# A change to a kernel

A Trainium2 kernel in Tile. Each change is traced through the code before it is run; then its result is given, and at the end why.

## The inputs

From the reference program:

~~~python
D_MODEL = 2048
BATCH = 1
SEQ = 1024
DEPTH = 1
ATT_HEADS = 8
ATT_QK_DIM = 64
ATT_V_DIM = 2 * ATT_QK_DIM
D_ATT = ATT_HEADS * ATT_V_DIM
D_ATT_QK = ATT_HEADS * 2 * ATT_QK_DIM
Q_BLOCK = 128
D_SSM = D_MODEL // 2
SSM_GROUP = 16
SSM_GROUPS = D_SSM // SSM_GROUP
SSM_STATE = 64
DT_MIN = 1e-3
DT_MAX = 1e-1
IN_SIZES = (D_ATT_QK, D_ATT_QK, D_ATT, D_ATT, D_SSM, D_SSM, D_MODEL, D_MODEL)
N_IN = sum(IN_SIZES)
RMS_EPS = 1e-6
kernel_name = "hybrid_diffattn_s5_gated_block"
_drawn_inputs = setup_inputs
def setup_inputs(seed: int = 0) -> dict:
    key = jax.random.key(seed)
    ks = jax.random.split(key, 24)
    f32 = jnp.float32
    L = DEPTH
    def nrm(k, shape, std):
        return jax.random.normal(k, shape, f32) * std
    n_idx = jnp.arange(SSM_STATE, dtype=f32)
    lam_re = -0.5 + nrm(ks[10], (L, SSM_GROUPS, SSM_STATE), 0.01)
    lam_im = math.pi * n_idx[None, None, :] + nrm(ks[11], (L, SSM_GROUPS, SSM_STATE), 0.01)
    log_dt = jax.random.uniform(ks[12], (L, SSM_GROUPS), f32,
                                minval=math.log(DT_MIN), maxval=math.log(DT_MAX))
    return {
        "x": jax.random.normal(ks[0], (BATCH, SEQ, D_MODEL), f32),
        "ln_gain": 1.0 + nrm(ks[1], (L, D_MODEL), 0.02),
        "w_in": nrm(ks[2], (L, D_MODEL, N_IN), D_MODEL ** -0.5),
        "q_norm_gain": 1.0 + nrm(ks[3], (L, ATT_QK_DIM), 0.02),
        "k_norm_gain": 1.0 + nrm(ks[4], (L, ATT_QK_DIM), 0.02),
        "lambda_q1": nrm(ks[5], (L, ATT_QK_DIM), 0.1),
        "lambda_k1": nrm(ks[6], (L, ATT_QK_DIM), 0.1),
        "lambda_q2": nrm(ks[7], (L, ATT_QK_DIM), 0.1),
        "lambda_k2": nrm(ks[8], (L, ATT_QK_DIM), 0.1),
        "subln_gain": 1.0 + nrm(ks[9], (L, ATT_V_DIM), 0.02),
        "ssm_lambda_re": lam_re,
        "ssm_lambda_im": lam_im,
        "ssm_log_dt": log_dt,
        "ssm_b_re": nrm(ks[13], (L, SSM_GROUPS, SSM_STATE, SSM_GROUP), (2.0 * SSM_GROUP) ** -0.5),
        "ssm_b_im": nrm(ks[14], (L, SSM_GROUPS, SSM_STATE, SSM_GROUP), (2.0 * SSM_GROUP) ** -0.5),
        "ssm_c_re": nrm(ks[15], (L, SSM_GROUPS, SSM_GROUP, SSM_STATE), (2.0 * SSM_STATE) ** -0.5),
        "ssm_c_im": nrm(ks[16], (L, SSM_GROUPS, SSM_GROUP, SSM_STATE), (2.0 * SSM_STATE) ** -0.5),
        "ssm_d": 1.0 + nrm(ks[17], (L, D_SSM), 0.1),
        "w_glu": nrm(ks[18], (L, D_SSM, D_SSM), D_SSM ** -0.5),
        "b_glu": nrm(ks[19], (L, D_SSM), 0.01),
        "w_proj_att": nrm(ks[20], (L, D_ATT, D_MODEL), D_ATT ** -0.5),
        "w_proj_ssm": nrm(ks[21], (L, D_SSM, D_MODEL), D_SSM ** -0.5),
        "w_out": nrm(ks[22], (L, D_MODEL, D_MODEL), D_MODEL ** -0.5),
    }
def setup_inputs(seed=0):
    import zlib
    import numpy as np
    out = dict(_drawn_inputs(seed))
    spreads = {}
    factors = {'ln_gain': 4.846,
     'q_norm_gain': 8.0,
     'k_norm_gain': 8.0,
     'lambda_q1': 200.0,
     'lambda_q2': 3.864,
     'lambda_k2': 5.941,
     'subln_gain': 38.651,
     'ssm_lambda_re': 64.0,
     'ssm_lambda_im': 61.696,
     'ssm_log_dt': 62.12,
     'ssm_b_re': 64.0,
     'ssm_b_im': 64.0,
     'ssm_c_re': 64.0,
     'ssm_c_im': 64.0,
     'ssm_d': 4.386,
     'b_glu': 186.821}
    for name, (base, spread) in spreads.items():
        noise = np.random.default_rng([zlib.crc32(name.encode()), seed]).standard_normal(out[name].shape)
        drawn = base * np.exp(spread * noise) if base else spread * noise
        out[name] = __import__('jax').numpy.asarray(drawn.astype(out[name].dtype))
    for name, factor in factors.items():
        out[name] = (out[name] * factor).astype(out[name].dtype)
    return out
~~~

## The kernel

This version passes the check below. Parts that the changes do not touch are left out, as marked.

~~~python
import math
from contextlib import ExitStack
import concourse.bass as bass
import concourse.tile as tile
from concourse import mybir
from concourse._compat import with_exitstack
from concourse.masks import make_identity
F32 = mybir.dt.float32
F32R = mybir.dt.float32r
I32 = mybir.dt.int32
AF = mybir.ActivationFunctionType
ALU = mybir.AluOpType
AX = mybir.AxisListType
PSUM = bass.MemoryType.PSUM
DRAM = bass.MemoryType.DRAM
P = 128
S = 1024
DM = 2048
H = 8
KT = DM // P
NT = S // P
G = 64
CH = 16
NST = 64
TC = 8
NPAIR = G // 2
NP = 1
WT = 512
PRE = 8
TAIL = 8
LAG_T = 2
LAG_V = 4
PEB = 3
ORDER = (4, 0, 5, 1, 6, 2, 7, 3)
def QUOTA(i):
    return 7 if i < 28 else 0 if i < 32 else 6
EPS = 1e-6
LAM_INIT = 0.8 - 0.6 * math.exp(-0.3 * 0)
NEG = -1.0e30
C_LNG = 0
C_GQ = C_LNG + KT
C_GK = C_GQ + 1
C_SUB = C_GK + 1
C_BGLU = C_SUB + 1
C_LRE = C_BGLU + 8
C_LIM = C_LRE + NPAIR
C_LDT = C_LIM + NPAIR
C_D = C_LDT + NPAIR
N_SMALL = C_D + NPAIR
@with_exitstack
def hybrid_block(ctx: ExitStack, tc: tile.TileContext, x_t, x_n, w_t, w_v, w_glu, w_pa, w_ps,
                 w_out, small, lams, ssm_bc, out, dbg=None):
    nc = tc.nc
    V, A, Q, T, D = nc.vector, nc.scalar, nc.gpsimd, nc.tensor, nc.sync
    def after(ins, other):
        tc.add_manual_dep(ins.ins, other.ins.name,
                          mybir.DependencyInfo(mybir.DependencyClass.Sync, mybir.DependencyReason.DATA),
                          reason="order of loads")
    const = ctx.enter_context(tc.tile_pool(name="const", bufs=1))
    dram = ctx.enter_context(tc.tile_pool(name="dram", bufs=1, space=DRAM))
    wpool = ctx.enter_context(tc.tile_pool(name="wpool", bufs=3))
    def split(hi, lo, src, eng=None):
        A.activation(hi, src, AF.Copy)
        (eng or V).tensor_tensor(lo, src, hi.bitcast(F32), ALU.subtract)
    def load_w(src, n, mark=None, eng=None):
        raw = wpool.tile([P, n, WT // n], F32, name="w_raw", tag="w_raw", bufs=2)
        ins = D.dma_start(raw, src)
        if mark is not None:
            after(ins, mark)
        hi = wpool.tile([P, n, WT // n], F32R, name="w_hi", tag="w_hi")
        lo = wpool.tile([P, n, WT // n], F32R, name="w_lo", tag="w_lo")
        split(hi, lo, raw, eng)
        return hi, lo
    def newton_rsqrt(pool, y, v, n):
        s = pool.tile(list(v.shape), F32, name=n + "_s", tag=n + "_s", bufs=1)
        yi = y.bitcast(I32)
        V.tensor_scalar(yi, v.bitcast(I32), 1, None, ALU.arith_shift_right)
        V.tensor_scalar(yi, yi, -1.0, float(0x5F3759DF), ALU.mult, ALU.add)
        for _ in range(4):
            V.tensor_tensor(s, y, y, ALU.mult)
            V.tensor_tensor(s, s, v, ALU.mult)
            V.tensor_scalar(s, s, -0.5, 1.5, ALU.mult, ALU.add)
            V.tensor_tensor(y, y, s, ALU.mult)
    def exact_exp(pool, out_, x, n):
        sh = list(x.shape)
        xc = pool.tile(sh, F32, name=n + "xc")
        kf = pool.tile(sh, F32, name=n + "kf")
        r = pool.tile(sh, F32, name=n + "r")
        p = pool.tile(sh, F32, name=n + "p")
        ki = pool.tile(sh, I32, name=n + "ki")
# ... lines 91 to 106 left out
    def exact_sincos(pool, sn, cs, th, n):
        sh = list(th.shape)
        def new(m):
            return pool.tile(sh, F32, name=n + m)
# ... lines 111 to 151 left out
    def cmul(eng, ore, oim, are, aim, bre, bim, t1, t2):
        eng.tensor_tensor(t1, are, bre, ALU.mult)
        eng.tensor_tensor(t2, aim, bim, ALU.mult)
        eng.tensor_tensor(ore, t1, t2, ALU.subtract)
        eng.tensor_tensor(t1, are, bim, ALU.mult)
        eng.tensor_tensor(t2, aim, bre, ALU.mult)
        eng.tensor_tensor(oim, t1, t2, ALU.add)
    sm = const.tile([P, N_SMALL], F32, name="sm")
    ident = const.tile([P, P], F32, name="ident")
    idr = const.tile([P, P], F32R, name="idr")
    maskr = const.tile([P, P], F32R, name="maskr")
    ones2 = const.tile([P, 2], F32, name="ones2")
    sel = const.tile([P, 160], F32R, name="sel")
    gqk = const.tile([P, 1], F32, name="gqk")
    sub8 = const.tile([P, 1], F32, name="sub8")
    nlam = const.tile([P, 1], F32, name="nlam")
    rstd = const.tile([P, NT], F32, name="rstd")
    d_k = dram.tile([H, P, S], F32, name="d_k")
    d_qs = [dram.tile([H, P, S], F32, name=f"d_q{i}") for i in range(2)]
    d_ks = [dram.tile([H, P, S], F32, name=f"d_k{i}") for i in range(2)]
    d_vs = [dram.tile([S, 1024], F32, name=f"d_v{i}") for i in range(2)]
    d_za = dram.tile([H, P, S], F32, name="d_za")
    d_zs = dram.tile([8, P, S], F32, name="d_zs")
    d_ga = dram.tile([KT, P, S], F32, name="d_ga")
    d_gs = dram.tile([KT, P, S], F32, name="d_gs")
    d_yg = dram.tile([8, P, S], F32, name="d_yg")
    d_ys = dram.tile([8, P, S], F32, name="d_ys")
    d_ps = dram.tile([KT, P, S], F32, name="d_ps")
    d_o = dram.tile([H, P, S], F32, name="d_o")
    d_row = dram.tile([1, S], F32, name="d_row")
    d_rk = dram.tile([16, S], F32, name="d_rk")
    d_f = dram.tile([H, S], F32, name="d_f")
    d_kz = dram.tile([NPAIR, 32, 256], F32, name="d_kz")
# ... lines 185 to 190 left out
    with tc.tile_pool(name="mk", bufs=1) as mk:
        maskt = mk.tile([P, P], F32, name="maskt")
# ... lines 193 to 200 left out
    def act_half(pool, loader):
        ah = [pool.tile([P, 512], F32R, name="ah", tag=f"ah{k}") for k in range(8)]
        al = [pool.tile([P, 512], F32R, name="al", tag=f"al{k}") for k in range(8)]
        for k in range(8):
            loader(k, ah[k], al[k])
        return ah, al
    def run(steps):
        for _ in steps:
            pass
    def proj_steps(src, a, ps, eng=None):
        ah, al = a
        for k in range(8):
            if k % 4 == 0:
                wh, wl = load_w(src[:, k:k + 4], 4, eng=eng)
            for n, (w, b) in enumerate(((wh, ah), (wh, al), (wl, ah))):
                T.matmul(ps, lhsT=w[:, k % 4], rhs=b[k], start=(k == 0 and n == 0), stop=(k == 7 and n == 2))
                yield
    def proj_half(src, a, ps):
        run(proj_steps(src, a, ps))
        return ps
    def ps_tile(t, ct, a, psum, ev, tag, eng=None):
        tk = slice(t * 512, (t + 1) * 512)
        ps = psum.tile([P, 512], F32, name="pc", tag="pc")
        yield from proj_steps(w_ps[ct], a, ps, eng)
        z = ev.tile([P, 512], F32, name="z", tag=tag)
        D.dma_start(z, d_gs[ct, :, tk])
        V.tensor_tensor(z, z, ps, ALU.mult)
        D.dma_start(d_ps[ct, :, tk], z)
    def plain_inputs(src, t, ald):
        tk = slice(t * 512, (t + 1) * 512)
        def ld(k, hi, lo):
            r = ald.tile([P, 512], F32, name="ar", tag="ar")
            D.dma_start(r, src[k, :, tk])
            split(hi, lo, r)
        return ld
    def glu_half(t, act, ald, psum, tag, ev, tags):
# ... lines 237 to 239 left out
        for ct in range(8):
            ps = proj_half(w_glu[ct], a, psum.tile([P, 512], F32, name="pg", tag=tag))
            sg = ev.tile([P, 512], F32, name="sg", tag=tags[1])
            A.activation(sg, ps, AF.Sigmoid, bias=sm[:, C_BGLU + ct:C_BGLU + ct + 1])
            r = ev.tile([P, 512], F32, name="r", tag=tags[0])
            D.dma_start(r, d_yg[ct, :, tk])
            z = ev.tile([P, 512], F32, name="z", tag=tags[2])
# ... lines 247 to 250 left out
    with ExitStack() as pa_ctx:
        hpool = pa_ctx.enter_context(tc.tile_pool(name="hpool", bufs=1))
        hh = [hpool.tile([P, S], F32R, name=f"hh{k}") for k in range(KT)]
        hl = [hpool.tile([P, S], F32R, name=f"hl{k}") for k in range(KT)]
        rbc = hpool.tile([P, S], F32, name="rbc")
        ssm_ctx = ExitStack()
        par = ssm_ctx.enter_context(tc.tile_pool(name="par", bufs=1, side="right"))
        acc = pa_ctx.enter_context(tc.tile_pool(name="acc", bufs=4, space=PSUM))
        sps_ctx = ExitStack()
        sps = sps_ctx.enter_context(tc.tile_pool(name="sps", bufs=1, space=PSUM))
        first = load_w(w_t[8, :, 0:4], 4)
        pw = par.tile([P, 2, NPAIR, 9], F32, name="pw")
        coef = par.tile([P, 2, NPAIR], F32, name="coef")
        r8 = par.tile([P, NPAIR], F32, name="r8")
        elo = par.tile([P, 2, NPAIR, 16], F32, name="elo")
        ehi = par.tile([P, 2, NPAIR, 8], F32, name="ehi")
        idc = par.tile([32, CH], F32, name="idc")
        bd = par.tile([P, NP, 2, 32], F32, name="bd")
        cbh = par.tile([P, NP, 2, 256], F32R, name="cbh")
        cbl = par.tile([P, NP, 2, 256], F32R, name="cbl")
        sst = par.tile([P, 2, NP, P], F32, name="sst")
        stg = pa_ctx.enter_context(tc.tile_pool(name="stg", bufs=2))
        with tc.tile_pool(name="pro", bufs=1) as pro:
            for k in range(KT):
                xr = pro.tile([P, S], F32, name="xr", tag="xr", bufs=4)
# ... lines 276 to 279 left out
            s2 = pro.tile([P, 2, NT], F32, name="s2")
            ss = pro.tile([P, NT], F32, name="ss")
            for t in range(NT):
                for i in range(2):
                    xn = pro.tile([P, S], F32, name="xn", tag="xr", bufs=4)
# ... lines 285 to 289 left out
            rt = sps.tile([NT, P], F32, name="rt", tag="tr", bufs=2)
            T.transpose(rt, rstd, ident)
            rts = pro.tile([NT, P], F32, name="rts")
# ... lines 293 to 295 left out
        def params():
            with tc.tile_pool(name="pro2", bufs=1, side="right") as pro:
                params_(pro)
        def params_(pro):
            lm = pro.tile([P, 4, 64], F32, name="lm")
            D.dma_start(lm, lams.to_broadcast([P, 4, 64]))
            lp = pro.tile([P, 2, 64], F32, name="lp")
            V.tensor_tensor(lp, lm[:, 0:2], lm[:, 2:4], ALU.mult)
            ls = pro.tile([P, 2], F32, name="ls")
            V.tensor_reduce(ls, lp, AX.X, ALU.add)
            le = pro.tile([P, 2], F32, name="le")
# ... lines 307 to 309 left out
            def new(n):
                return pro.tile([P, NPAIR], F32, name=n)
# ... lines 312 to 318 left out
            V.tensor_tensor(th, lim, dt, ALU.mult)
            exact_sincos(pro, sn, cs, th, "sc")
            V.memset(pw[:, 0, :, 0], 1.0)
            V.memset(pw[:, 1, :, 0], 0.0)
            V.tensor_tensor(pw[:, 0, :, 1], mag, cs, ALU.mult)
            V.tensor_tensor(pw[:, 1, :, 1], mag, sn, ALU.mult)
            pt1 = pro.tile([P, NPAIR, 8], F32, name="pt1")
            pt2 = pro.tile([P, NPAIR, 8], F32, name="pt2")
# ... lines 327 to 376 left out
            zz = pro.tile([P, 1, P], F32, name="zz")
# ... lines 378 to 380 left out
        def proj_t(src, pre=None):
            ps = [acc.tile([P, 512], F32, name="acc", tag="acc") for _ in range(2)]
            for k4 in range(0, KT, 4):
                wh, wl = pre if pre is not None and k4 == 0 else load_w(src[:, k4:k4 + 4], 4)
                for j in range(4):
                    k = k4 + j
                    for n, (w, a) in enumerate(((wh, hh), (wh, hl), (wl, hh))):
                        for t in range(2):
                            T.matmul(ps[t], lhsT=w[:, j], rhs=a[k][:, t * 512:(t + 1) * 512],
                                     start=(k == 0 and n == 0), stop=(k == KT - 1 and n == 2))
            return ps
        def ssm_tile(ct, ut):
            unat = sp.tile([P, 8, TC, CH], F32, name="unat", tag="b1")
            utv = ut.rearrange("p (c j) -> p j c", j=TC)
            for b in range(2):
                tp = sps.tile([P, 4, P], F32, name="tp", tag="tr", bufs=2)
                for j in range(4):
                    T.transpose(tp[:, j], utv[:, TC - 1 - (4 * b + j)], ident)
                A.activation(unat[:, :, 4 * b:4 * b + 4, :].rearrange("p g j c -> p j g c"),
                             tp.rearrange("p j (g c) -> p j g c", c=CH), AF.Copy)
            ynat = sp.tile([P, TC, 8, CH], F32, name="ynat", tag="b2")
            for q in range(4):
                ssm_unit(ct, q, unat, ynat)
            yt = sp.tile([P, P, TC], F32, name="yt", tag="b1")
            for b in range(2):
                tp = sps.tile([P, 4, P], F32, name="tp", tag="tr", bufs=2)
                for j in range(4):
                    T.transpose(tp[:, j], ynat[:, 4 * b + j].rearrange("p g c -> p (g c)"), ident)
                A.activation(yt[:, :, 4 * b:4 * b + 4].rearrange("p c j -> p j c"), tp, AF.Copy)
            D.dma_start(d_yg[ct], yt.rearrange("p c j -> p (c j)"))
        def ssm_unit(ct, q, unat, ynat):
            p0 = ct * 4 + q
            pr = slice(p0, p0 + NP)
            tp = sps.tile([P, 2, P], F32, name="tp", tag="tr", bufs=2)
            for g in range(2):
                T.transpose(tp[:, g], unat[:, 2 * q + g].rearrange("p j c -> p (j c)"), ident)
            uh = sp.tile([P, 2, P], F32R, name="uh")
            ul = sp.tile([P, 2, P], F32R, name="ul")
            split(uh, ul, tp)
            bc = sp.tile([P, NP, 4, CH], F32, name="bc")
            D.dma_start(bc, ssm_bc[:, pr])
            bb = sp.tile([P, 2, NP, CH], F32, name="bb")
            s1 = sp.tile([P, NP, 9, CH], F32, name="s1")
            s2 = sp.tile([P, NP, 9, CH], F32, name="s2")
            cf = [coef[:, i, pr].unsqueeze(2).to_broadcast([P, NP, CH]) for i in range(2)]
            cmul(Q, bb[:, 0], bb[:, 1], bc[:, :, 0], bc[:, :, 1], cf[0], cf[1], s1[:, :, 0], s2[:, :, 0])
            bp = sp.tile([P, 2, NP, TC, CH], F32, name="bp", tag="bp")
# ... lines 428 to 430 left out
            ca = sp.tile([P, 2, NP, 9, CH], F32, name="ca")
# ... lines 432 to 448 left out
            tp = sps.tile([P, NP, 2, 2, 64], F32, name="tp", tag="tr", bufs=2)
            for r in range(NP):
                for i in range(2):
                    T.transpose(tp[:, r, :, i], bp[:, i, r].rearrange("p j c -> p (j c)"), ident)
            bh = sp.tile([P, 2, P], F32R, name="bh")
            bl = sp.tile([P, 2, P], F32R, name="bl")
            tpf = tp.rearrange("p r g i n -> p (r g) (i n)")
            split(bh, bl, tpf)
            gp = sps.tile([32, NP, P], F32, name="gp", tag="v")
# ... lines 458 to 461 left out
            gs = sp.tile([32, NP, P], F32, name="gs", tag="f1")
# ... lines 463 to 467 left out
            kr = sp.tile([P, 2, P], F32, name="kr", tag="bp")
# ... lines 469 to 472 left out
            kh = sp.tile([P, 2, P], F32R, name="kh")
            kl = sp.tile([P, 2, P], F32R, name="kl")
            split(kh, kl, kr, Q)
            vp = sps.tile([P, NP, 2, P], F32, name="vp", tag="v")
# ... lines 477 to 481 left out
            vs = sp.tile([P, 2, NP, P], F32, name="vs")
            for g2 in range(2):
                for i in range(2):
                    dst = vs[64 * g2:64 * g2 + 64, i]
                    src = vp[64 * i:64 * i + 64, :, g2]
                    if g2 == i:
                        V.tensor_copy(dst, src)
                    else:
                        A.activation(dst, src, AF.Copy)
            ex = sp.tile([P, 2, NP, 8, 16], F32, name="ex")
            eh = [ehi[:, i, pr].unsqueeze(3).to_broadcast([P, NP, 8, 16]) for i in range(2)]
            el = [elo[:, i, pr].unsqueeze(2).to_broadcast([P, NP, 8, 16]) for i in range(2)]
            e1 = sp.tile([P, NP, 8, 16], F32, name="e1", tag="s1")
            e2 = sp.tile([P, NP, 8, 16], F32, name="e2", tag="s2")
# ... lines 496 to 498 left out
            f1 = sp.tile([P, NP, P], F32, name="f1", tag="f1")
            f2 = sp.tile([P, NP, P], F32, name="f2")
            ro = sp.tile([P, 2, NP, P], F32, name="ro")
# ... lines 502 to 518 left out
            sh = sp.tile([P, 2, NP, P], F32R, name="sh")
            sl = sp.tile([P, 2, NP, P], F32R, name="sl")
            split(sh, sl, sst, Q)
            yp = sps.tile([P, NP, 256], F32, name="yp", tag="y")
# ... lines 523 to 527 left out
                for g2 in range(2):
                    g = 2 * r + g2
                    for m, (u, k) in enumerate(((uh, kh), (uh, kl), (ul, kh))):
                        T.matmul(yp[:, r, g2 * P:(g2 + 1) * P], lhsT=u[:, g], rhs=k[:, g],
                                 start=False, stop=(m == 2), skip_group_check=True)
            ypf = yp.rearrange("p r n -> p (r n)")
            w1 = sp.tile([P, 256], F32, name="w1", tag="ro")
            A.activation(w1, ypf, AF.Square)
            V.tensor_scalar(w1, w1, 0.044715, 1.0, ALU.mult, ALU.add)
            V.tensor_tensor(w1, w1, ypf, ALU.mult)
            A.activation(w1, w1, AF.Sigmoid, scale=2.0 * math.sqrt(2.0 / math.pi))
            V.tensor_tensor(ynat[:, :, 2 * q:2 * q + 2, :].rearrange("p j g c -> p g j c"),
                            w1.rearrange("p (g j c) -> p g j c", g=2, c=CH),
                            yp.rearrange("p r (g j c) -> p (r g) j c", g=2, c=CH), ALU.mult)
        rq = const.tile([P, 16, NT], F32, name="rq")
        nrq = const.tile([P, 16, NT], F32, name="nrq")
        nps = [sps.tile([P, 512], F32, name=f"nps{t}", tag=("v", "y")[t]) for t in range(2)]
        def qk_norms():
            for t in range(2):
                rb = rbc[0:32, t * 512:(t + 1) * 512]
                v = stg.tile([32, 512], F32, name="nv", tag="st")
                y = stg.tile([32, 512], F32, name="ny", tag="sq")
                V.scalar_tensor_tensor(v, nps[t][0:32], 1.0 / 64, rb, ALU.mult, ALU.mult)
                V.tensor_tensor(v, v, rb, ALU.mult)
                V.tensor_scalar(v, v, EPS, None, ALU.add)
                newton_rsqrt(stg, y, v, "nr")
                V.tensor_tensor(y, y, rb, ALU.mult)
                D.dma_start(d_rk[:, t * 512:(t + 1) * 512], y[16:32])
                tp = sps.tile([P, 4, 32], F32, name="rqp", tag="tr", bufs=2)
                for j in range(4):
                    T.transpose(tp[:, j], y[:, j * P:(j + 1) * P], ident[0:32, 0:32])
                V.tensor_copy(rq[:, :, 4 * t:4 * t + 4].rearrange("p a t -> p t a"), tp[:, :, 0:16])
            V.tensor_scalar(nrq, rq, -1.0, None, ALU.mult)
        def norms(src, row, t):
            sq = stg.tile([P, 512], F32, name="sq", tag="sq")
            A.activation(sq, src, AF.Square)
            hi, lo = split_tiles()
            split(hi, lo, sq)
            for n, m in enumerate((hi, lo)):
                T.matmul(nps[t], lhsT=sel[:, 32 - row:160 - row], rhs=m,
                         start=(row == 0 and n == 0), stop=(row == 30 and n == 1), skip_group_check=True)
        def store2(dst, hi, lo):
            for d_, s_ in zip(dst, (hi, lo)):
                D.dma_start(d_, s_.bitcast(F32))
        def split_tiles():
            return (stg.tile([P, 512], F32R, name="sh_", tag="sh_"),
                    stg.tile([P, 512], F32R, name="sl_", tag="sl_", bufs=1))
        def evac_q(ps, h):
            for t in range(2):
                tk = slice(t * 512, (t + 1) * 512)
                hi, lo = split_tiles()
                A.activation(hi, ps[t], AF.Copy, scale=gqk)
                V.scalar_tensor_tensor(lo, ps[t], gqk, hi.bitcast(F32), ALU.mult, ALU.subtract)
                store2([d[h, :, tk] for d in d_qs], hi, lo)
                norms(ps[t], 2 * h, t)
        def evac_k(ps, h):
            for t in range(2):
                st = stg.tile([P, 512], F32, name="st", tag="st")
                A.activation(st, ps[t], AF.Copy)
                D.dma_start(d_k[h, :, t * 512:(t + 1) * 512], st)
                norms(ps[t], 16 + 2 * h, t)
        def norm_k(h):
            for t in range(2):
                tk = slice(t * 512, (t + 1) * 512)
                st = stg.tile([P, 512], F32, name="st", tag="st")
                D.dma_start(st, d_k[h, :, tk])
                rb = stg.tile([P, 512], F32, name="rb", tag="sq")
                for c in range(2):
                    D.dma_start(rb[64 * c:64 * c + 64], d_rk[2 * h + c:2 * h + c + 1, tk].to_broadcast([64, 512]))
                V.tensor_tensor(st, st, rb, ALU.mult)
                hi, lo = split_tiles()
                split(hi, lo, st)
                store2([d[h, :, tk] for d in d_ks], hi, lo)
        def evac_gate(ps, dst, silu):
            for t in range(2):
                st = stg.tile([P, 512], F32, name="st", tag="st")
                sg = stg.tile([P, 512], F32, name="sg", tag="sq")
                V.tensor_tensor(st, ps[t], rbc[:, t * 512:(t + 1) * 512], ALU.mult)
                A.activation(sg, st, AF.Sigmoid)
                if silu:
                    Q.tensor_tensor(st, st, sg, ALU.mult)
                    D.dma_start(dst[:, t * 512:(t + 1) * 512], st)
                else:
                    D.dma_start(dst[:, t * 512:(t + 1) * 512], sg)
        def do_u(ct):
            ps = proj_t(w_t[ct], None)
            ut = sp.tile([P, S], F32, name="ut", tag="b2")
            for t in range(2):
                V.tensor_tensor(ut[:, t * 512:(t + 1) * 512], ps[t], rbc[:, t * 512:(t + 1) * 512], ALU.mult)
            return ut
        rest = []
        for i in range(8):
            rest += [("q", i), ("k", i)]
        rest += [("qn", 0)]
        more = [("zs", i) for i in range(8)] + [("za", i) for i in range(8)]
        more += [("gs", i) for i in range(KT)] + [("ga", i) for i in range(KT)]
        for i, m in enumerate(more):
            rest += [m, ("nk", i)] if i < H else [m]
        def do_rest(todo, pre=None):
            for kind, i in todo:
                if kind == "q":
                    evac_q(proj_t(w_t[8 + i], pre), i)
                    pre = None
                elif kind == "k":
                    evac_k(proj_t(w_t[16 + i]), i)
                elif kind == "qn":
                    qk_norms()
                elif kind == "nk":
                    norm_k(i)
                elif kind == "za":
                    evac_gate(proj_t(w_t[24 + i]), d_za[i], True)
                elif kind == "zs":
                    evac_gate(proj_t(w_t[32 + i]), d_zs[i], True)
                elif kind == "ga":
                    evac_gate(proj_t(w_t[40 + i]), d_ga[i], False)
                else:
                    evac_gate(proj_t(w_t[56 + i]), d_gs[i], False)
        def do_v(vst):
            for cb in range(2):
                for th in range(2):
                    ps = [acc.tile([P, 512], F32, name="acc", tag="acc") for _ in range(4)]
                    for k in range(KT):
                        wh, wl = load_w(w_v[cb, :, k:k + 1], 1)
                        for t in range(4):
                            tt = slice((4 * th + t) * P, (4 * th + t + 1) * P)
                            for n, (a, w) in enumerate(((hh, wh), (hh, wl), (hl, wh))):
                                T.matmul(ps[t], lhsT=a[k][:, tt], rhs=w[:, 0],
                                         start=(k == 0 and n == 0), stop=(k == KT - 1 and n == 2))
                    for t in range(4):
                        tt = 4 * th + t
                        hi, lo = (vst.tile([P, 512], F32R, name=n, tag=n) for n in ("vsh", "vsl"))
                        A.activation(hi, ps[t], AF.Copy, scale=rstd[:, tt:tt + 1])
                        V.scalar_tensor_tensor(lo, ps[t], rstd[:, tt:tt + 1], hi.bitcast(F32), ALU.mult, ALU.subtract)
                        store2([d[tt * P:(tt + 1) * P, cb * 512:(cb + 1) * 512] for d in d_vs], hi, lo)
        do_rest(rest[:3], first)
        params()
        sp = ssm_ctx.enter_context(tc.tile_pool(name="sp", bufs=1, side="right"))
        do_rest(rest[3:17])
        rest = rest[17:]
        for ct in range(8):
            ut = do_u(ct)
            ssm_tile(ct, ut)
            n = 7 if ct < 6 else 5 if ct == 6 else 3
            n = 10 if ct < 1 else 8 if ct < 2 else 5
            do_rest(rest[:n])
            rest = rest[n:]
        ssm_ctx.close()
        sps_ctx.close()
        ac2 = ctx.enter_context(tc.tile_pool(name="ac2", bufs=1, space=PSUM, side="right"))
        with tc.tile_pool(name="vst", bufs=4, side="right") as vst:
            do_v(vst)
        act = ctx.enter_context(tc.tile_pool(name="act", bufs=1, side="right"))
        tags = ("st", "sq", "sh_")
        with tc.tile_pool(name="ald", bufs=2, side="right") as ald:
            glu_half(0, act, ald, acc, "acc", stg, tags)
            do_rest(rest[:4])
            glu_half(1, act, ald, acc, "acc", stg, tags)
            do_rest(rest[4:])
            psa0 = act_half(act, plain_inputs(d_ys, 0, ald))
            with tc.tile_pool(name="acg", bufs=2, space=PSUM, side="right") as acg:
                for ct in range(PRE):
                    run(ps_tile(0, ct, psa0, acg, stg, "st"))
    sums = const.tile([P, H, NT, 2], F32, name="sums")
    ssq = const.tile([P, H, NT], F32, name="ssq")
    ev = ctx.enter_context(tc.tile_pool(name="ev", bufs=2, side="right"))
    with ExitStack() as at:
        kq = at.enter_context(tc.tile_pool(name="kq", bufs=2))
        pex = at.enter_context(tc.tile_pool(name="pex", bufs=2))
        wtp = at.enter_context(tc.tile_pool(name="wtp", bufs=1))
        osp = at.enter_context(tc.tile_pool(name="osp", bufs=2))
        tiny = at.enter_context(tc.tile_pool(name="tiny", bufs=6))
        ssp = at.enter_context(tc.tile_pool(name="ssp", bufs=2, space=PSUM))
        tps = at.enter_context(tc.tile_pool(name="tps", bufs=1, space=PSUM))
        marks = {}
        def load_head(h):
            def load(dst, src):
                ins = D.dma_start(dst.bitcast(F32), src)
                if h == 1:
                    after(ins, marks[0])
            qs, kh, kl = [], [], []
            for c in range(2):
                rows = slice(64 * c, 64 * c + 64)
                q_, k1, k2 = (kq.tile([P, S], F32R, name=n, tag=f"{n}{c}") for n in ("qs", "kh", "kl"))
                for e in range(2):
                    load(q_[64 * e:64 * e + 64], d_qs[e][h, rows])
                    load(k1[64 * e:64 * e + 64], d_ks[0][h, rows])
                    load(k2[64 * e:64 * e + 64], d_ks[1][h, rows])
                qs.append(q_)
                kh.append(k1)
                kl.append(k2)
            vs = [kq.tile([P, NT, P], F32R, name=n, tag=n) for n in ("vh", "vl")]
            for v_, d_ in zip(vs, d_vs):
                load(v_, d_[:, h * P:(h + 1) * P].rearrange("(t p) c -> p t c", p=P))
            return qs, kh, kl, vs
        def weights(h, tt, ld):
            qs, kh, kl, _ = ld
            w = (tt + 1) * P
            pc = [pex.tile([P, S], F32, name="pe", tag=f"pe{c}", bufs=PEB - c) for c in range(2)]
            su = tiny.tile([P, 2], F32, name="su", tag="su")
            mx = tiny.tile([P, 2], F32, name="mx", tag="mx")
            if w <= 512:
                both = ssp.tile([P, 2, 512], F32, name="s2", tag="s")
                sc = [both[:, c] for c in range(2)]
            for c in range(2):
                if w > 512:
                    one = ssp.tile([P, S], F32, name="s", tag="s")
                    sc = [one, one]
                for b in range(0, w, 512):
                    n = min(512, w - b)
                    for m, kk in enumerate((kh[c], kl[c])):
                        T.matmul(sc[c][:, b:b + n], lhsT=qs[c][:, tt * P:(tt + 1) * P],
                                 rhs=kk[:, b:b + n], start=(m == 0), stop=(m == 1 and b + n < w),
                                 skip_group_check=True)
                T.matmul(sc[c][:, w - P:w], lhsT=idr, rhs=maskr, start=False, stop=True,
                         skip_group_check=True)
                V.tensor_scalar(pc[c][:, 0:w], sc[c][:, 0:w], nrq[:, 2 * h + c, tt:tt + 1], None,
                                ALU.mult, ALU.min, accum_out=mx[:, c:c + 1])
                ins = A.activation(pc[c][:, 0:w], pc[c][:, 0:w], AF.Exp, bias=mx[:, c:c + 1],
                                   scale=-1.0, accum_out=su[:, c:c + 1])
                marks.setdefault(0, ins)
            rs = sums[:, h, tt]
            V.reciprocal(rs, su)
            rr = tiny.tile([P, 1], F32, name="rr", tag="rr")
            V.scalar_tensor_tensor(rr, rs[:, 1:2], su[:, 0:1], nlam, ALU.mult, ALU.mult)
            V.scalar_tensor_tensor(pc[0][:, 0:w], pc[1][:, 0:w], rr, pc[0][:, 0:w], ALU.mult, ALU.add)
            return pc[0]
        def transpose_w(tt, w, wt):
            t = tt % 4
            for j0 in range(0, tt + 1, 4):
                n = min(4, tt + 1 - j0)
                tp = tps.tile([P, 4, P], F32, name="tp", tag="tp", bufs=2)
                for j in range(n):
                    T.transpose(tp[:, j], w[:, (j0 + j) * P:(j0 + j + 1) * P], ident)
                split(wt[0][:, j0:j0 + n, t * P:(t + 1) * P], wt[1][:, j0:j0 + n, t * P:(t + 1) * P],
                      tp[:, 0:n])
        def values(h, qb, wt, ld):
            nk = 4 * qb + 4
            vh, vl = ld[3]
            wth, wtl = wt
            op = tps.tile([P, 512], F32, name="op", tag="op")
            for j in range(nk):
                q0 = max(0, j - 4 * qb) * P
                for m, (v_, w_) in enumerate(((vh, wth), (vh, wtl), (vl, wth))):
                    T.matmul(op[:, q0:], lhsT=v_[:, j], rhs=w_[:, j, q0:],
                             start=(j == 0 and m == 0), stop=(j == nk - 1 and m == 2),
                             skip_group_check=True)
            tk = slice(qb * 512, (qb + 1) * 512)
            os_ = osp.tile([P, 512], F32, name="os", tag="os")
            A.activation(os_, op, AF.Copy, scale=sub8)
            za = osp.tile([P, 512], F32, name="oz", tag="oz", bufs=1)
            D.dma_start(za, d_za[h, :, tk])
            sq = osp.tile([P, 512], F32, name="osq", tag="osq", bufs=1)
            A.activation(sq, op, AF.Square)
            Q.tensor_tensor(os_, os_, za, ALU.mult)
            D.dma_start(d_o[h, :, tk], os_)
            return sq
        def sums_of(h, qb, sq):
            sm_ = tps.tile([P, 4, 2], F32, name="osm", tag="tp", bufs=2)
            for t in range(4):
                T.matmul(sm_[:, t], lhsT=sq[:, t * P:(t + 1) * P], rhs=ones2, start=True, stop=True)
            V.tensor_copy(ssq[:, h, 4 * qb:4 * qb + 4], sm_[:, :, 0])
        late = []
        def put(i, f):
            late.append((i, f))
            late.sort(key=lambda a: a[0])
        def drain(i):
            while late and late[0][0] <= i:
                late.pop(0)[1]()
        def filler():
            for ct in range(PRE, KT):
                yield from ps_tile(0, ct, psa0, ac2, ev, "z", Q)
            psa.append(act_half(act, plain_inputs(d_ys, 1, ev)))
            for ct in range(KT - TAIL):
                yield from ps_tile(1, ct, psa[0], ac2, ev, "z", Q)
        psa = []
        fill = filler()
        def feed(n):
            for _ in range(n):
                next(fill, None)
        with tc.manual_schedule(engines={T.engine}):
            for h in range(H):
                ld = load_head(h)
                wts = [[wtp.tile([P, 4 * qb + 4, 512], F32R, name=n, tag=f"{n}{qb}") for n in ("wth", "wtl")]
                       for qb in range(2)]
                for n, tt in enumerate(ORDER):
                    i = h * NT + n
                    qb = tt // 4
                    w = weights(h, tt, ld)
                    q = QUOTA(i)
                    feed(q - q // 2)
                    put(i + LAG_T, lambda a=(tt, w, wts[qb]): transpose_w(*a))
                    if tt % 4 == 3:
                        def vals(i=i, h=h, qb=qb, wt=wts[qb], ld=ld):
                            sq = values(h, qb, wt, ld)
                            put(i + LAG_V + 1, lambda: sums_of(h, qb, sq))
                        put(i + LAG_V, vals)
                    drain(i)
                    feed(q // 2)
            feed(1000)
            drain(1000)
        fr = tiny.tile([P, H, NT], F32, name="fr", tag="fr", bufs=1)
        V.tensor_scalar(ssq, ssq, 1.0 / P, None, ALU.mult)
        V.tensor_tensor(ssq, ssq, sums[:, :, :, 0], ALU.mult)
        V.tensor_tensor(ssq, ssq, sums[:, :, :, 0], ALU.mult)
        V.tensor_scalar(ssq, ssq, EPS, None, ALU.add)
        newton_rsqrt(tiny, fr, ssq, "fr")
        V.tensor_tensor(fr, fr, sums[:, :, :, 0], ALU.mult)
        fp = tps.tile([64, P], F32, name="fp", tag="tp", bufs=2)
        T.transpose(fp, fr.rearrange("p h t -> p (h t)"), ident)
        fs = tiny.tile([64, P], F32, name="fs", tag="fs", bufs=1)
        V.tensor_copy(fs, fp)
        D.dma_start(d_f.rearrange("h (t p) -> (h t) p", p=P), fs)
    mg = ctx.enter_context(tc.tile_pool(name="mg", bufs=1))
    po = ctx.enter_context(tc.tile_pool(name="po", bufs=5, space=PSUM))
    ac3 = ctx.enter_context(tc.tile_pool(name="ac3", bufs=2, space=PSUM))
    prp = ctx.enter_context(tc.tile_pool(name="prp", bufs=3))
    def pa_inputs(t, pool):
        tk = slice(t * 512, (t + 1) * 512)
        def ld(k, hi, lo):
            r = prp.tile([P, 512], F32, name="pr", tag="pr")
            D.dma_start(r, d_o[k, :, tk])
            f = prp.tile([P, 512], F32, name="pf", tag="pf")
            D.dma_start(f, d_f[k:k + 1, tk].to_broadcast([P, 512]))
            V.tensor_tensor(r, r, f, ALU.mult)
            split(hi, lo, r)
        return act_half(pool, ld)
    halves = [pa_inputs(0, mg)]
    for ct in range(KT - TAIL, KT):
        run(ps_tile(1, ct, psa[0], ac2, ev, "z"))
    halves.append(pa_inputs(1, act))
    for t in range(2):
        tk = slice(t * 512, (t + 1) * 512)
        mh, ml = [], []
        for ct in range(KT):
            ps = proj_half(w_pa[ct], halves[t], ac3.tile([P, 512], F32, name="pc", tag="pc"))
            z = ev.tile([P, 512], F32, name="z", tag="z")
            D.dma_start(z, d_ga[ct, :, tk])
            r = ev.tile([P, 512], F32, name="r", tag="r")
            D.dma_start(r, d_ps[ct, :, tk])
            V.tensor_tensor(z, z, ps, ALU.mult)
            V.tensor_tensor(r, r, z, ALU.add)
            mh.append(mg.tile([P, 512], F32R, name="mh", tag=f"mh{ct}"))
            ml.append(mg.tile([P, 512], F32R, name="ml", tag=f"ml{ct}"))
            split(mh[ct], ml[ct], r)
        for cb in range(4):
            ps = [po.tile([P, 512], F32, name="o", tag="o") for _ in range(4)]
            for k in range(KT):
                wh, wl = load_w(w_out[cb, :, k:k + 1], 1)
                for i in range(4):
                    tt = slice(i * P, (i + 1) * P)
                    for n, (a, w) in enumerate(((mh, wh), (mh, wl), (ml, wh))):
                        T.matmul(ps[i], lhsT=a[k][:, tt], rhs=w[:, 0],
                                 start=(k == 0 and n == 0), stop=(k == KT - 1 and n == 2))
            for i in range(4):
                tt = slice((4 * t + i) * P, (4 * t + i + 1) * P)
                r = ev.tile([P, 512], F32, name="r", tag="r")
                D.dma_start(r, x_n[tt, cb * 512:(cb + 1) * 512])
                V.tensor_tensor(r, r, ps[i], ALU.add)
                D.dma_start(out[tt, cb * 512:(cb + 1) * 512], r)
    if dbg is not None:
        loc = locals()
        for k, ap in dbg.items():
            D.dma_start(ap, loc[k])
def layout(np, inputs):
    f = {k: np.asarray(v) for k, v in inputs.items()}
    def rep(a):
        return np.concatenate([a, a], axis=0)
    x = f["x"][0]
    w = f["w_in"][0]
    d = {}
    d["x_t"] = x.T.reshape(KT, P, S).transpose(1, 0, 2)
    d["x_n"] = x
    cols = np.concatenate([w[:, 4096:5120], w[:, 0:1024], w[:, 1024:2048], w[:, 3072:4096],
                           w[:, 5120:6144], w[:, 6144:8192], w[:, 8192:10240]], axis=1)
    def tiles(m):
        k, n = m.shape
        return m.reshape(k // P, P, n // P, P).transpose(2, 1, 0, 3)
    def wide(m):
        k, n = m.shape
        return m.reshape(k // P, P, n // 512, 512).transpose(2, 1, 0, 3)
    d["w_t"] = tiles(cols)
    d["w_v"] = wide(w[:, 2048:3072])
    d["w_glu"] = tiles(f["w_glu"][0])
    d["w_pa"] = tiles(f["w_proj_att"][0])
    d["w_ps"] = tiles(f["w_proj_ssm"][0])
    d["w_out"] = wide(f["w_out"][0])
    def pairs(a):
        a = a.reshape((NPAIR, 2, NST) + a.shape[2:])
        a = np.moveaxis(a, 0, 2)
        return a.reshape((P,) + a.shape[2:])
    ldt = np.repeat(f["ssm_log_dt"][0][:, None], NST, axis=1)
    dd = f["ssm_d"][0].reshape(NPAIR, 32).T
    dd = np.concatenate([dd, dd, dd, dd], axis=0)
    d["small"] = np.concatenate([
        f["ln_gain"][0].reshape(KT, P).T, rep(f["q_norm_gain"][0][:, None]),
        rep(f["k_norm_gain"][0][:, None]), f["subln_gain"][0][:, None],
        f["b_glu"][0].reshape(8, P).T, pairs(f["ssm_lambda_re"][0]), pairs(f["ssm_lambda_im"][0]),
        pairs(ldt), dd], axis=1)
    d["lams"] = np.stack([f["lambda_q1"][0], f["lambda_q2"][0], f["lambda_k1"][0], f["lambda_k2"][0]])[None]
    d["ssm_bc"] = np.stack([
        pairs(f["ssm_b_re"][0]), pairs(f["ssm_b_im"][0]),
        pairs(f["ssm_c_re"][0].transpose(0, 2, 1)), pairs(f["ssm_c_im"][0].transpose(0, 2, 1))], axis=2)
    return d
_INS = ["x_t", "x_n", "w_t", "w_v", "w_glu", "w_pa", "w_ps", "w_out", "small", "lams", "ssm_bc"]
def kernel(**inputs):
    import numpy as _np
    import concourse.bacc as _bacc
    from concourse.bass_utils import run_bass_kernel_spmd as _run
    laid = layout(_np, inputs)
    nc = _bacc.Bacc("TRN2", target_bir_lowering=False, num_devices=1)
    arrays, args = {}, []
    for name in _INS:
        a = _np.ascontiguousarray(laid[name])
        arrays[f"in_{name}_dram"] = a
        args.append(nc.dram_tensor(f"in_{name}_dram", a.shape, mybir.dt.from_np(a.dtype), kind="ExternalInput").ap())
    args.append(nc.dram_tensor("out_0_dram", (S, DM), F32, kind="ExternalOutput").ap())
    with tile.TileContext(nc, schedule_with_timeline_sim=True) as tc:
        hybrid_block(tc, *args)
    r = _run(nc, [arrays], core_ids=[0])
    return r.results[0]["out_0_dram"].reshape(1, S, DM)
~~~

## The check

Each version is built for the chip and then run in the instruction-level simulator with its race detector on. The run must end, and the outputs must be finite and agree with the reference within bounds. A version can fail by a data race, a semaphore race, a deadlock, NaN or inf, wrong values, a read of memory that it has not written, or a refusal by the build. The simulator fills memory that was never written with NaN and refuses most reads of bytes that still belong to an earlier tile. Tile gives a tile its slot at its first write; tiles of one tag take their slots in the order in which the code first writes them, while other ready work may be reordered; a deadlock over slots is found when the kernel is built. The race detector takes semaphore waits and drains, with what follows from them, as order. Queue order serves between TensorE's matmuls and transposes, except in the row-tile case below; on another engine it does not order a compute instruction's write after an earlier compute instruction's read, whatever the distance. It also counts as data races, when nothing orders them, two engines on one PSUM bank and 32-partition quadrant, reads included; two matmuls from different row tiles of one tiling mode into one bank and quadrant; and two Pool instructions in which different Q7 cores both read or both write the same 16 partitions, the cores being counted from each operand's start partition. A wait on an engine's compute instruction covers its earlier compute instructions. Most reads of SBUF or PSUM bytes last written under another tensor's name are refused, padding included.

## Change 1, to the kernel above

~~~diff
--- before.py
+++ after.py
@@ -727,11 +727,10 @@
             mx = tiny.tile([P, 2], F32, name="mx", tag="mx")
             if w <= 512:
                 both = ssp.tile([P, 2, 512], F32, name="s2", tag="s")
-                sc = [both[:, c] for c in range(2)]
+                sc = [both[:, 0], both[:, 1]]
+            else:
+                sc = [ssp.tile([P, S], F32, name="s", tag="s") for _ in range(2)]
             for c in range(2):
-                if w > 512:
-                    one = ssp.tile([P, S], F32, name="s", tag="s")
-                    sc = [one, one]
                 for b in range(0, w, 512):
                     n = min(512, w - b)
                     for m, kk in enumerate((kh[c], kl[c])):
@@ -740,6 +739,7 @@
                                  skip_group_check=True)
                 T.matmul(sc[c][:, w - P:w], lhsT=idr, rhs=maskr, start=False, stop=True,
                          skip_group_check=True)
+            for c in range(2):
                 V.tensor_scalar(pc[c][:, 0:w], sc[c][:, 0:w], nrq[:, 2 * h + c, tt:tt + 1], None,
                                 ALU.mult, ALU.min, accum_out=mx[:, c:c + 1])
                 ins = A.activation(pc[c][:, 0:w], pc[c][:, 0:w], AF.Exp, bias=mx[:, c:c + 1],
@@ -782,7 +782,7 @@
             D.dma_start(d_o[h, :, tk], os_)
             return sq
         def sums_of(h, qb, sq):
-            sm_ = tps.tile([P, 4, 2], F32, name="osm", tag="tp", bufs=2)
+            sm_ = tps.tile([P, 4, 2], F32, name="osm", tag="op")
             for t in range(4):
                 T.matmul(sm_[:, t], lhsT=sq[:, t * P:(t + 1) * P], rhs=ones2, start=True, stop=True)
             V.tensor_copy(ssq[:, h, 4 * qb:4 * qb + 4], sm_[:, :, 0])
@@ -819,7 +819,7 @@
                     if tt % 4 == 3:
                         def vals(i=i, h=h, qb=qb, wt=wts[qb], ld=ld):
                             sq = values(h, qb, wt, ld)
-                            put(i + LAG_V + 1, lambda: sums_of(h, qb, sq))
+                            put(i + LAG_V + 0.5, lambda: sums_of(h, qb, sq))
                         put(i + LAG_V, vals)
                     drain(i)
                     feed(q // 2)
~~~

### Trace

1. Hunks in order.
 - Hunk 1, in `weights`: for w > 512 it makes two `ssp` tiles (tag "s", [P, S] fp32, 4 KiB = 2 banks each) before the c loop. For w <= 512 `sc` names the same two halves of `both`.
 - Hunk 2: splits the c loop, so all score and mask matmuls of c=0 and c=1 come before the two `V.tensor_scalar`/`A.activation` pairs.
 - Hunk 3: `sm_` in `sums_of` moves from tag "tp" (bufs=2) to tag "op" (pool default, 1 slot).
 - Hunk 4: the key of `sums_of` goes from i+5 to i+4.5.

2. PSUM space. `pa_ctx` is closed by then. `ac2` has 1 bank, "s" 2×2 = 4, "tp" 2, "op" 1, together 8. `sm_` needs 32 bytes in a 2 KiB slot. The total stays at 8 banks.

3. Does holding two "s" tiles exhaust two slots? At tt=4, w=640: c=0 fills banks of slot 0 with b=0 (n=512) and b=512 (n=128), then the mask at 512:640; c=1 fills slot 1. Next comes tt=0, w=128, needing one slot; it waits for the c=0 `V.tensor_scalar`, the only reader of that tile. Then tt=5 takes two, each freed by an earlier vector read. One call never needs more than two, and no third "s" tile is written between c=0's first write and c=1's reader.

4. Can that vector reader wait on later TensorE work? It writes `pc[0]`, tag pe0 with `bufs=PEB - c` = 3. Unit i needs the slot of i-3, whose last reader is `transpose_w(i-3)`, run by `drain(i-1)`, ahead of unit i's matmuls on the hand-ordered TensorE. pe1 has 2 slots, and its last reader is the vector combine in unit i-2. `mx` and `su` have 6 slots. No cycle arises.

5. Accumulation bits. Each 512-column block begins with `start=(m == 0)` in its own bank, and the mask matmul uses `start=False` inside the last block's columns. For w=1024 the mask hits 896:1024 in bank 1, after both m matmuls. For `both`, c=0 and c=1 lie in separate banks, so c=1's `start` clears none of c=0's bits. The Trainium skill's PSUM page gives the clear as one 2 KiB bank by the written quadrants.

6. Bank conflict: could VectorE read c=0 while TensorE writes c=1? These are different banks in either branch. A reuse of the slot is gated by Tile's release after the read.

7. Now "op" with one slot: is the sequence op, sm_, op, sm_ kept? In ORDER, tt=7 comes at n=6 and tt=3 at n=7. Head 0: `vals` keys are 10 and 11. `drain(10)` pops vals(6), put at i=6 and so ahead of the transposes put at 8; it then puts `sums_of` at 10.5, which is > 10 and stays. `drain(11)` pops 10.5 first, then vals(7) at 11. That puts sums at 11.5, popped in `drain(12)`. The order is op, sm_, op, sm_.

8. The middle head h=4 has i=38, 39: 42, 42.5, 43, 43.5, the same. The last has i=62, 63: `drain(1000)` takes transposes 64 and 65, vals 66, then the just inserted 66.5, then 67, then 67.5. The `while` loop rereads the sorted list, so both sums run.

9. Does `sm_` overwrite `op` too early, or wait for ever? `op` has two readers, `A.activation(os_, op, ...)` and `A.activation(sq, op, AF.Square)`; slot release covers both, and `sums_of` reads `sq` anyway. Those activations need slots "os" (2) and "osq" (1). The earlier `sq` is last read by the earlier `sums_of`, now ahead on TensorE even of the next `values`. "oz" is freed by the GpSimd multiply. The next `op` write waits for `V.tensor_copy(ssq...)`, which needs only `sm_`. The chain runs forward.

10. Contents: `sm_[:, t]` is written for all four t, each with `start=True`, and `[:, :, 0]` is read, all under its own name. Later starts clear bits, not data. `op` at j=0 writes all 512 columns with q0=0 before accumulation.

11. Transposes of the next head into `wth1`: unit 8's transpose (key 10) still follows vals(6). `marks.setdefault(0, ins)` still records the first Exp before `load_head(1)`. `fp` in "tp" loses only a neighbour. Operands and engines are unchanged.

12. Weighing: the riskiest new access is `sm_` in the single "op" slot. It is closed by `put(i + LAG_V + 0.5, ...)`, which places each sum before the next `values`. No fault was found; the forecast is that the version passes.

Verdict before the run: it passes the check (chance of passing: 94 in 100).

### Result

The version passed the check.

## Why change 1 passed

A near version deadlocked:

~~~text
DeadlockException: Deadlock detected!
Tile ah_18729 (needed by I-18747, InstActivation from kernel.py::63) is waiting for a slot of tag 'ah0' of pool 'act' (bufs=1); all of that tag's slots are held by ah_16891.
Tile ah_18730 (needed by I-18751, InstActivation from kernel.py::63) is waiting for a slot of tag 'ah1' of pool 'act' (bufs=1); all of that tag's slots are held by ah_16892.
Tile ar_18753 (needed by I-18754, InstDMACopy from kernel.py::233) is waiting for a slot of tag 'ar' (without tag= or offset=, a tile's tag is its name) of pool 'ev' (bufs=2); all of that tag's slots are held by ar_18745, ar_18749.
[cut]
~~~

From that version to this one:

~~~diff
--- before.py
+++ after.py
@@ -820,5 +820,5 @@
                         def vals(i=i, h=h, qb=qb, wt=wts[qb], ld=ld):
                             sq = values(h, qb, wt, ld)
-                            put(i + LAG_V + 1, lambda: sums_of(h, qb, sq))
+                            put(i + LAG_V + 0.5, lambda: sums_of(h, qb, sq))
                         put(i + LAG_V, vals)
                     drain(i)
~~~

The easiest place to break is the single "op" slot, now shared by `op` and `sm_`, beside `osq`, which has `bufs=1`. The line that keeps it right is `put(i + LAG_V + 0.5, lambda: sums_of(h, qb, sq))`.

`vals` for units 6 and 7 have keys 10 and 11. At 10.5 the first sums run before `vals` of unit 7, so "op" is written op, sm_, op, sm_, and the first `sq` is read before the second needs its slot.

In the near version the first sums get key 11. `late.sort` is stable and `vals` of unit 7 was put earlier, so it runs first. Then `sm_` needs the slot held by the second `op`; that `op` is freed only after `A.activation(sq, op, AF.Square)`; that write needs the `osq` slot held by the first `sq`; and that is freed only by the waiting sums. The rule, tag slots and list order, comes from the code.

The cut message does not name this pair. Its waits for `ah0`, `ah1` and `ar` are likely downstream: the hand-ordered TensorE stops, so the filler matmuls that read the held `ah` tiles never run. In the starting kernel the same key was safe because `sm_` used tag "tp" with `bufs=2`. The build gave no program, so nothing reached a chip.

The trace in hindsight. The forecast was right. Step 7 decided it by running the keys 10, 10.5, 11, 11.5 through `drain`, and step 9 closed the loop with "osq" at one slot and the earlier `sq` read ahead of the next `values`. Recounted: 8 PSUM banks, keys 42 to 43.5 for head 4, 66 to 67.5 at the end, three pe0 slots and two pe1 slots all agree with the code. The result settles, for build and simulator, the doubt over two "s" tiles held at once and over the "op" slot. No step rested on left-out lines. The trace did not work out what key i+5 would have done.

To carry over. When a tile moves into a one-slot tag used by deferred work, run the deferral list by hand, ties included, and check that each use's last reader is issued before the next use, together with any other one-slot tag that reader needs.
